# A change to a kernel

A Trainium2 kernel in raw Bass. Each change is traced through the code before it is run; then its result is given, and at the end why.

## The inputs

From the reference program:

~~~python
D_MODEL = 1024
BATCH = 1
SEQ = 512
DEPTH = 2
N_MIXERS = 2
N_POOL_LAYERS = (DEPTH + 1) // 2
N_MLA_LAYERS = DEPTH // 2
POOL_WINDOWS = (2, 4, 8, 16)
N_POOL_GROUPS = len(POOL_WINDOWS)
POOL_GROUP = D_MODEL // N_POOL_GROUPS
N_HEADS = D_MODEL // 128
QK_NOPE_DIM = 128
QK_ROPE_DIM = 64
V_HEAD_DIM = 128
Q_LORA_RANK = 3 * D_MODEL // 8
KV_LORA_RANK = D_MODEL // 8
QK_HEAD_DIM = QK_NOPE_DIM + QK_ROPE_DIM
ROPE_THETA = 10000.0
Q_BLOCK = 128
D_FF = ((8 * D_MODEL // 3 + 255) // 256) * 256
RMS_EPS = 1e-6
DEPTH_2 = 1
PLE_DIM = 256
D_MIX = D_MODEL
HEAD_DIM = 64
CONV_W = D_MIX // 4
CONV_K = 3
NSA_HEADS = 6
NSA_KV_HEADS = 2
NSA_GROUP = NSA_HEADS // NSA_KV_HEADS
NSA_W = NSA_HEADS * HEAD_DIM
NSA_KV_W = NSA_KV_HEADS * HEAD_DIM
CMP_BLOCK = 32
CMP_STRIDE = 16
SLC_BLOCK = 64
SLC_TOPK = 16
WIN = 512
FORCE_SCORE = 1e4
DIL_PAIRS = ((128, 1), (512, 4), (2048, 16))
DIL_HEADS_PER_PAIR = 2
DIL_HEADS = DIL_HEADS_PER_PAIR * len(DIL_PAIRS)
DIL_BLOCK = 128
def setup_inputs(seed=0):
    out = dict(first_inputs(seed))
    for name, value in second_inputs(seed + 1).items():
        if name != "x":
            out[name + "_2"] = value
    return out
def setup_inputs(seed=0):
    import zlib
    import numpy as np
    out = dict(_drawn_inputs(seed))
    spreads = {}
    factors = {'norm_mix': 3.482,
     'norm_ffn': 3.234,
     'norm_final': 8.878,
     'pool_scale': 3.473,
     'mla_q_norm': 8.0,
     'mla_kv_norm': 8.0,
     'conv_b_2': 78.855,
     'norm_mix_2': 5.715,
     'cmp_pe_2': 25.025,
     'p_2': 8.0,
     'cmp_w1_2': 3.026,
     'w_ple_gate_2': 8.0,
     'w_ple_proj_2': 8.0}
    for name, (base, spread) in spreads.items():
        noise = np.random.default_rng([zlib.crc32(name.encode()), seed]).standard_normal(out[name].shape)
        drawn = base * np.exp(spread * noise) if base else spread * noise
        out[name] = __import__('jax').numpy.asarray(drawn.astype(out[name].dtype))
    for name, factor in factors.items():
        out[name] = (out[name] * factor).astype(out[name].dtype)
    return out
~~~

## The kernel

This version passes the check below. Parts that the changes do not touch are left out, as marked.

~~~python
from contextlib import ExitStack
import concourse.bass as bass
from concourse import mybir
F32 = mybir.dt.float32
F32R = mybir.dt.float32r
I32 = mybir.dt.int32
ALU = mybir.AluOpType
ACT = mybir.ActivationFunctionType
AX = mybir.AxisListType
P = 128
T = 512
NB = T // P
D = 1024
KD = D // P
# ... lines 15 to 31 left out
    for name, count in (("pool", 1), ("gateup0", 22), ("down0", 16), ("mla_down", 3), ("heads", 4), ("mla_o", 4),
                        ("gateup1", 22), ("down1", 16), ("w_in", 17), ("w_out", 4), ("ple_proj", 1), ("ple_gate", 4)):
# ... lines 34 to 47 left out
def program(nc, a, out):
    ctx = ExitStack()
    with ctx:
        def sb(name, shape, dt=F32, stack=ctx):
            return stack.enter_context(nc.sbuf_tensor(name, shape, dt))
        sems = {}
        def sem(name):
            if name not in sems:
                sems[name] = ctx.enter_context(nc.semaphore(name))
            return sems[name]
# ... lines 58 to 61 left out
        def mark(name):
            engine = next(e for e, names in MARKS.items() if name in names)
            assert MARKS[engine][given[engine]] == name
            given[engine] += 1
            return sem(engine), 1
        xg_hi = sb("xg_hi", [P, KD, T], F32R)
        xg_lo = sb("xg_lo", [P, KD, T], F32R)
# ... lines 69 to 71 left out
        ident = sb("ident", [P, P])
# ... lines 73 to 75 left out
        rstd = sb("rstd", [P, T])
        root = sb("root", [P, T])
        squares = sb("squares", [P, 2, T])
        sq_sum = sb("sq_sum", [P, T])
        sq_sum2 = sb("sq_sum2", [P, T])
        ident_r = sb("ident_r", [P, P], F32R)
        causal = sb("causal", [P, P], F32R)
# ... lines 83 to 89 left out
        bank = [psum[:, i, :] for i in range(8)]
# ... lines 91 to 132 left out
        mix_mem = ExitStack()
        pn_hi = sb("pn_hi", [P, NB, (NB + 1) * P], F32R, mix_mem)
        pn_lo = sb("pn_lo", [P, NB, (NB + 1) * P], F32R, mix_mem)
        ptc_lo = sb("ptc_lo", [96, 2, T], F32R, mix_mem)
        q_st = sb("q_st", [P, 6, T], F32R, mix_mem)
        k_st = sb("k_st", [P, 4, 2, T], F32R, mix_mem)
        v_st = sb("v_st", [P, 3, 2, NB, P], F32R, mix_mem)
# ... lines 140 to 154 stand in the diff
        cpe = [x.rearrange("p a t -> p (a t)").rearrange("p (l g n) -> p l g n", l=16, g=2) for x in (du[:, 0:2, :], du[:, 6:8, :])]
        pe_rows = du[0:32, 8, 0:2 * P].rearrange("p (j e) -> p j e", j=2)
        w2_t = du[0:64, 8, 2 * P:4 * P].rearrange("p (j d e) -> p j d e", j=2, d=2)
        ptc_hi = v_st[0:96, 2, :, :, :].rearrange("p g j d -> p g (j d)")
        p_cmp = squares[:, :, :].rearrange("p a t -> p (a t)")[:, 0:768]
        pt2_hi, pt2_lo = (x[:, :, :].rearrange("p (b j) t -> p b j t", b=2) for x in (xg_hi, xg_lo))
# ... lines 161 to 164 left out
        p_tok = sb("p_tok", [P, NB, 256], stack=tail_mem)
        p_hi = sb("p_hi", [P, 2, T], F32R, tail_mem)
        p_lo = sb("p_lo", [P, 2, T], F32R, tail_mem)
# ... lines 168 to 173 left out
        QN, KN, VV, QR = 0, 2, 4, 6
# ... lines 175 to 206 left out
        for j in range(17):
            n = FIRST["w_in"] + j
            c0, w = (256 * j, 256) if j < 9 else (2194 + 256 * (j - 9), 256 if j < 16 else 128)
# ... lines 210 to 262 left out
        KINDS = (["ab"] * 2 + ["ac"] * 2 + ["ah"] * 2 + ["az"] * 2 + ["nq"] * 3 + ["kc", "vc", "ks", "vs", "kw", "vw", "gate"]
                 + ["z"] * 3 + ["dq"] * 3 + ["dk"] * 3 + ["dv"] * 3 + ["z"] * 3)
        NT = len(KINDS)
        SCRATCHED = [t for t in range(NT) if KINDS[t] in ("nq", "ks", "vs", "kw", "vw", "gate")]
        VTILES = [t for t in range(NT) if KINDS[t] in ("vs", "vw")]
        def u_dst(t):
            kind = KINDS[t]
            if t < 8:
                return br[:, t, :]
            if kind in ("kc", "vc"):
                return kcv[:, int(kind == "vc"), 0:T]
            if kind == "z":
                return br[:, t - 18 if t < 21 else 3 + t - 30, :]
            if kind[0] == "d":
                return du[:, t - 21, :]
            return squares[:, SCRATCHED.index(t) % 2, :]
# ... lines 279 to 290 left out
        NSTEP = [(h, b, i) for h in range(6) for b in range(2) for i in (3, 2, 1, 0)]
        DSTEP = ((0, 3), (0, 2), (0, 1), (0, 0), (1, 2), (1, 3), (1, 1), (1, 0))
        D_BANK = (0, 3, 0, 2, 3, 0, 3, 0)
        D_FREE = (0, 0, 1, 1, 2, 4, 5, 6)
# ... lines 295 to 302 stand in the diff
        def d_fill(x, i, n):
            at = [d_cell(*D_BLOCKS[i][b], i) for b in D_FILLS[i][n]]
# ... lines 305 to 307 left out
            return bass.AP(x, at[0], [list(x[:, 0, 0:1].ap[0])] + steps + [[1, P]])
# ... lines 309 to 314 stand in the diff
            return psum[:, :, :].rearrange("p b t -> p (b t)")[:, D_BANK[x] * T:D_BANK[x] * T + d_width(x)]
        def d_probs(x):
            return (pm[:, :, :] if x % 2 == 0 else du[:, 0:3, :]).rearrange("p a t -> p (a t)")[:, 0:d_width(x)]
        def first_fill(x):
            return sum(len(D_FILLS[i]) for _, i in DSTEP[:x])
# ... lines 320 to 325 left out
        def _(sp):
            def load(n):
                if n >= 2:
                    sp.wait_ge(lo_sem, n - 1)
                for dst, src in unit_src[n]:
                    sp.dma_start(dst, src).then_inc(raw_sem[n % 2], 16)
            sp.dma_start(x_tok[:, 0:2, :], a["x"][0].rearrange("(i p) f -> p i f", p=P)[:, 0:2]).then_inc(sem("x_loaded0"), 16)
            sp.dma_start(x_tok[:, 2:4, :], a["x"][0].rearrange("(i p) f -> p i f", p=P)[:, 2:4]).then_inc(sem("x_loaded1"), 16)
# ... lines 334 to 341 left out
            sp.dma_start(masks0[:, :], a["c_masks"][:, 0, :]).then_inc(sem("mask_loaded"), 16)
            load(0)
            for l in range(2):
# ... lines 345 to 347 left out
                up, gate, down = (a[f"ffn_w_{x}"][l] for x in ("up", "gate", "down"))
# ... lines 349 to 351 left out
                with sp.Fori(0, 11) as i:
                    for j, src in enumerate((gv, uv)):
                        n = n0 + j
                        sp.wait_ge(lo_sem, i * 2 + (n - 1))
                        sp.dma_start(tiles256(raw(n), 8), src[:, :, bass.ds(i * 256, 256)]).then_inc(raw_sem[n % 2], 16)
                n0 = FIRST[f"down{l}"]
                with sp.Fori(0, 4) as q:
                    for j, (k0, nk) in enumerate(DOWN_SPLIT):
                        n = n0 + j
                        sp.wait_ge(lo_sem, q * 4 + (n - 1))
                        sp.dma_start(tiles256(raw(n), nk), dv[:, k0:k0 + nk, bass.ds(q * 256, 256)]).then_inc(raw_sem[n % 2], 16)
            n_mix, n_out = FIRST["w_in"], FIRST["w_out"]
# ... lines 364 to 370 stand in the diff
                             (a["cmp_w2_2"][0].rearrange("j a e -> a j e"), w2_t[:, :, 0, :]),
                             (a["cmp_w2_2"][0].rearrange("j a e -> a j e"), w2_t[:, :, 1, :]),
                             *((a["cmp_w1_2"][0, j].rearrange("(l p) c -> p l c", p=P), w1_t[:, j, :, :]) for j in range(2))):
                sp.dma_start(dst, src).then_inc(sem("mix_loaded"), 16)
            for n in range(n_mix + 2, n_out + 2):
                load(n)
                if n == n_mix + 8:
                    sp.wait_ge(sem("x_normed"), KD)
                    sp.dma_start(x_away, xT[:, :, :]).then_inc(sem("x_stored"), 16)
# ... lines 380 to 386 stand in the diff
            ov = out[0].rearrange("(i p) f -> p i f", p=P)
            for o in range(2 * NB):
                i, half = divmod(o, 2)
                sp.wait_ge(sem("out_ready"), o + 1)
                sp.dma_start(ov[:, i, half * T:(half + 1) * T], out_tok[:, o % 4, :]).then_inc(sem(f"out_stored{o % 4}"), 16)
            for o in range(4):
                sp.wait_ge(sem(f"out_stored{o}"), 32)
# ... lines 394 to 424 left out
        def _(act):
# ... lines 426 to 505 left out
            def mla():
# ... lines 507 to 511 left out
                def proj(pr, what):
# ... lines 513 to 516 left out
                    if what == "us":
                        act.wait_ge(sem("proj_tmp"), pr + 1)
                        src = squares[:, 0, :]
                    else:
                        act.wait_ge(sem("proj_done"), idx + 1)
                        src = bank[idx % 2][:, :]
                    dst = rotary_q(pr)[0] if what == "us" else xg_hi[:, {"q": QN, "k": KN, "v": VV}[what[0]] + h % 2, :]
# ... lines 524 to 619 left out
                    ready = (sem("u_free"), t + 1)
# ... lines 621 to 625 left out
                        act.activation(u_dst(t), u_dst(t), ACT.Silu).then_inc(sem("z_gate"), 1)
# ... lines 627 to 650 left out
            def keys_hi(j, g):
                for e in range(2):
                    act.activation(d_keys(j, g)[0][64 * e:64 * e + 64, :], du[64 * j:64 * j + 64, 3 + g, :], ACT.Copy).then_inc(sem("dk_hi"), 1)
            def nsa():
# ... lines 655 to 665 left out
                    act.wait_ge(sem("u_free"), KINDS.index("dq") + x // 2 + 1)
# ... lines 667 to 673 left out
                        act.wait_ge(sem("n_pv"), NB * (u - 1))
                    act.activation(pn_cells(pn_hi, u, i), bank[5 + s % 2][:, 0:(i + 1) * P].rearrange("p (j q) -> p j q", q=P),
                                   ACT.Copy).then_inc(sem("n_hi"), 1)
                for s in range(len(NSTEP) + 7):
                    if s >= 6 and (s - 6) % 8 == 7:
                        h = (s - 6) // 8
                        act.wait_ge(sem("n_pv"), 8 * h + 8)
                        if h:
                            act.wait_ge(sem("n_sum"), h)
                        act.activation(root[0:64, :], bank[7][64:128, :], ACT.Copy).then_inc(sem("n_out_act"), 1)
# ... lines 684 to 687 left out
                    if s == 3:
                        for g in range(2):
                            act.wait_ge(sem("c_turned"), g + 1)
                            act.activation(ptc_hi[:, g, :], c_bank(g)[0:96, :], ACT.Copy).then_inc(sem("c_hi"), 1)
# ... lines 692 to 696 left out
                    if s in (30, 34, 46):
                        g = (30, 34, 46).index(s)
# ... lines 699 to 709 stand in the diff
                    if x >= 2:
                        act.wait_ge(sem("d_turned"), first_fill(x - 1))
                    c = slice(x % 8, x % 8 + 1)
                    act.activation(d_probs(x), d_scores(x), ACT.Exp, bias=neg_max[:, c], accum_out=row_sum[:, c]).then_inc(sem("d_exp"), 1)
                def turned_hi(x):
                    j, i = DSTEP[x]
                    for n in range(len(D_FILLS[i])):
                        f = first_fill(x) + n
                        act.wait_ge(sem("d_turned"), f + 1)
# ... lines 719 to 768 stand in the diff
                        split_hi(n_pg + m // 2 + 1)
                    act.wait_ge(sem("ple_gate_done"), m + 1)
                    if m >= 2:
                        act.wait_ge(sem("ple_dve"), 3 * (m - 2) + 1)
                    act.activation((root, rstd)[m % 2][:, :], bank[m % 4][:, :], ACT.Sigmoid).then_inc(sem("ple_act"), 1)
                    act.wait_ge(sem("ple_dve"), 3 * m + 2)
                    act.activation(squares[:, m % 2, :], xR[:, m, :], ACT.Square).then_inc(sem("ple_act"), 1)
                    act.activation(emb[:, m, :], xR[:, m, :], ACT.Copy, scale=gain("norm_final_2", m)).then_inc(sem("fin_gained"), 1)
# ... lines 777 to 780 left out
                for o in range(1, 2 * NB, 2):
# ... lines 782 to 786 left out
                    act.activation(out_tok[:, o % 4, :], bank[o % 4][:, :], ACT.Copy, scale=fin[:, 1, 2 * i:2 * i + 1]).then_inc(sem("out_ready"), 1)
# ... lines 788 to 795 left out
        def _(dve):
# ... lines 797 to 900 left out
            def mla():
# ... lines 902 to 945 left out
                def proj(pr, what):
# ... lines 947 to 962 left out
                    else:
                        src = ps
# ... lines 965 to 1014 left out
                dve.memset(sq_sum[:, :], 0.0).then_inc(*mark("attn_clear"))
                dve.wait_ge(*at("attn_clear"))
                for u in range(1, 5):
                    split_lo(FIRST["mla_o"] + u)
                    for m in (2 * u - 2, 2 * u - 1):
                        dve.wait_ge(sem("mla_o_done"), m + 1)
                        dve.tensor_tensor(xT[:, m, :], bank[m % 4][:, :], xT[:, m, :], ALU.add).then_inc(sem("attn_dve"), 1)
                        chain("attn", m, m, gain("norm_ffn", 8 + m))
            def compress(t):
                st = sem("cmp_step")
                pc = p_cmp.rearrange("p (x n) -> p x n", n=32)
                def wide(k):
                    return cst[:, k, :].rearrange("p (x o) -> p x o", o=1).to_broadcast([P, 24, 32])
                def by_head(k):
                    return cst[:, k, :].rearrange("p (g i h) -> p g i h", g=2, h=3)
                if t == 13:
                    dve.wait_ge(*at("pe_turned"))
# ... lines 1032 to 1037 stand in the diff
                        for g in range(2):
                            for par in range(2):
                                r = slice(64 * g, 64 * g + 64)
                                win = bass.AP(kcv.tensor, kcv[r, kv, par:par + 1].offset, [list(kcv[r, kv, 0:1].ap[0]), [2, 16], [16, 32]])
                                off = pe_cols[r, kv, par:32:2].rearrange("p (l o) -> p l o", o=1).to_broadcast([64, 16, 32])
                                dve.tensor_tensor(cpe[kv][64 * par:64 * par + 64, :, g, :], win, off, ALU.add).then_inc(sem("cmp_windows"), 1)
                if t == 17:
                    dve.wait_ge(sem("cmp_kv_hi"), 1)
                    dve.tensor_tensor(kc_st[:, 1, :, :].rearrange("p g n -> p (g n)"), CMP_BANKS[0][:, 0:64],
                                      kc_st[:, 0, :, :].bitcast(F32).rearrange("p g n -> p (g n)"), ALU.subtract).then_inc(sem("cmp_kv_lo"), 1)
                    dve.wait_ge(sem("cmp_kv_hi"), 2)
                    dve.tensor_tensor(vc_st[:, :, 64:128], CMP_BANKS[1][0:96, 0:P].rearrange("n (g e) -> n g e", g=2),
                                      vc_st[:, :, 0:64].bitcast(F32), ALU.subtract).then_inc(sem("cmp_kv_lo"), 1)
# ... lines 1051 to 1061 left out
                if t == 20:
# ... lines 1063 to 1071 left out
                    dve.tensor_tensor(by_head(3), by_head(2), gates[:, :, 0:18:3].rearrange("p i (g h) -> p g i h", g=2), ALU.mult).then_inc(st, 1)
                    dve.wait_ge(st, 7)
                    dve.tensor_tensor(pc, pc, wide(3), ALU.mult).then_inc(*mark("cmp_probs"))
            def w_in():
# ... lines 1076 to 1078 left out
                dve.reciprocal(rstd[:, :], root[:, :]).then_inc(*mark("ffn1_rstd"))
                dve.wait_ge(*at("ffn1_rstd"))
                dve.wait_ge(*at("inner_stat"))
                dve.tensor_tensor(sq_sum[:, :], bank[6][:, :], rstd[:, :], ALU.mult).then_inc(sem("inner_step"), 1)
                dve.wait_ge(sem("inner_step"), 1)
                dve.tensor_tensor(sq_sum[:, :], sq_sum[:, :], rstd[:, :], ALU.mult).then_inc(*mark("inner_ready"))
                dve.wait_ge(*at("inner_root"))
                dve.reciprocal(sq_sum2[:, :], root[:, :]).then_inc(sem("inner_step"), 1)
# ... lines 1087 to 1093 stand in the diff
                def conv(n):
                    c0 = 7 * n
                    tap = lambda k: gain("conv_w_2", 2 * k + n)
                    v, c, b, z = br[:, 2 + n, :], br[:, 4 + n, :], br[:, n, :], br[:, 6 + n, :]
                    dve.wait_ge(sem("u_free"), 8)
                    dve.tensor_tensor(v, v, c, ALU.mult).then_inc(cv, 1)
                    dve.wait_ge(cv, c0 + 1)
                    dve.tensor_scalar(c, v, tap(2), gain("conv_b_2", n), ALU.mult, ALU.add).then_inc(cv, 1)
                    for k in (1, 2):
                        dve.wait_ge(cv, c0 + 1 + k)
                        dve.scalar_tensor_tensor(c[:, k:T], v[:, 0:T - k], tap(2 - k), c[:, k:T], ALU.mult, ALU.add).then_inc(cv, 1)
                    dve.wait_ge(cv, c0 + 4)
                    dve.tensor_tensor(b, b, c, ALU.mult).then_inc(cv, 1)
                    dve.wait_ge(cv, c0 + 5)
                    dve.wait_ge(sem("conv_gate"), n + 1)
                    dve.tensor_tensor(z, z, b, ALU.mult).then_inc(cv, 2)
                for t in range(W_MAIN):
                    kind, dst = KINDS[t], u_dst(t)
                    dve.wait_ge(sem("u_done"), t + 1)
                    if t in SCRATCHED and SCRATCHED.index(t) >= 2:
                        last = SCRATCHED[SCRATCHED.index(t) - 2]
# ... lines 1115 to 1117 left out
                            dve.wait_ge(sem("nk_lo"), 4 + 4 * int(KINDS[last] == "kw"))
# ... lines 1119 to 1122 left out
                    dve.tensor_tensor(dst, u_bank(t)[:, :], sq_sum2[:, :], ALU.mult).then_inc(sem("u_free"), 1)
# ... lines 1124 to 1137 left out
                                                  ALU.subtract).then_inc(sem("nk_lo"), 1)
# ... lines 1139 to 1158 left out
            def add_halves(r, ps, dst, done, low, total):
                dve.tensor_tensor(total[r, :], ps[0:64, :], low[0:64, :], ALU.add).then_inc(sem("halves"), 1)
                sums[0] += 1
                dve.wait_ge(sem("halves"), sums[0])
                dve.tensor_tensor(dst, dst, total[r, :], ALU.mult).then_inc(done, 1)
            def keys_lo(j, g):
                r = slice(64 * j, 64 * j + 64)
                hi, lo = d_keys(j, g)
                dve.wait_ge(sem("dk_hi"), 6 * j + 2 * g + 2)
                for e in range(2):
                    dve.tensor_tensor(lo[64 * e:64 * e + 64, :], du[r, 3 + g, :], hi[r, :].bitcast(F32), ALU.subtract).then_inc(sem("dk_lo"), 1)
            sums = [0]
            def nsa():
                dve.wait_ge(sem("z_gate"), 3)
# ... lines 1173 to 1190 left out
                for s in range(len(NSTEP) + 7):
# ... lines 1192 to 1199 left out
                        add_halves(r, bank[7], br[r, h // 2, :], sem("n_sum"), root, sq_sum)
                    if 0 <= s - 4 < len(NSTEP):
                        turned_lo(s - 4)
                    if s == 3:
                        for g in range(2):
                            dve.wait_ge(sem("c_hi"), g + 1)
                            dve.tensor_tensor(ptc_lo[:, g, :], c_bank(g)[0:96, :], ptc_hi[:, g, :].bitcast(F32), ALU.subtract).then_inc(sem("c_lo"), 1)
                    w, step = divmod(s, 4)
                    if step == 0 and 0 < w <= NT - W_MAIN:
                        t = W_MAIN - 1 + w
                        dve.wait_ge(sem("u_done"), t + 1)
                        dve.tensor_tensor(u_dst(t), u_bank(t)[:, :], sq_sum2[:, :], ALU.mult).then_inc(sem("u_free"), 1)
                    elif s >= 7 and s % 8 in (7, 1, 2):
                        split_lo(FIRST["w_in"] + (W_MAIN + (s - 7) // 8 * 2) // 2 + 2, (7, 1, 2).index(s % 8))
                    if s >= 14 and s % 8 == 6:
                        x = (s - 14) // 8
                        r, other = slice(64 * (x % 2), 64 * (x % 2) + 64), slice(64 - 64 * (x % 2), 128 - 64 * (x % 2))
                        dve.wait_ge(sem("dq_hi"), x + 1)
                        dve.scalar_tensor_tensor(q_st[other, x, :], du[r, x // 2, :], 0.125, q_st[r, x, :].bitcast(F32),
# ... lines 1219 to 1225 stand in the diff
                    dve.tensor_reduce(neg_max[:, x % 8:x % 8 + 1], d_scores(x), AX.X, ALU.max, negate=True).then_inc(sem("d_max"), 1)
                def normalise(x):
                    c = slice(x % 8, x % 8 + 1)
# ... lines 1229 to 1232 left out
                def turned_lo(x):
                    i = DSTEP[x][1]
                    for n in range(len(D_FILLS[i])):
# ... lines 1236 to 1272 stand in the diff
                    if m % 2 == 0:
                        split_lo(n_out + m // 2 + 1)
                    dve.wait_ge(sem("w_out_done"), m + 1)
# ... lines 1276 to 1281 stand in the diff
                    dve.tensor_copy(emb[:, m, :], bank[4 + m % 2][:, :]).then_inc(sem("emb_ready"), 1)
                dve.wait_ge(sem("emb_ready"), KD)
                dve.wait_ge(*at("fin_clear"))
                pd = sem("ple_dve")
                for m in range(KD):
                    if m % 2 == 0 and m < 6:
                        split_lo(n_pg + m // 2 + 1)
                    gate = (root, rstd)[m % 2][:, :]
                    dve.wait_ge(sem("ple_act"), 2 * m + 1)
                    dve.tensor_tensor(gate, gate, emb[:, m, :], ALU.mult).then_inc(sem("ple_step"), 1)
                    dve.wait_ge(sem("ple_step"), m + 1)
                    dve.wait_ge(sem("w_out_added"), KD)
                    dve.tensor_tensor(xR[:, m, :], xR[:, m, :], gate, ALU.add).then_inc(pd, 2)
                    dve.wait_ge(sem("ple_act"), 2 * m + 2)
                    dve.wait_ge(pd, 3 * m)
                    dve.tensor_tensor(sq_sum[:, :], sq_sum[:, :], squares[:, m % 2, :], ALU.add).then_inc(pd, 1)
# ... lines 1298 to 1316 left out
        def _(pe):
# ... lines 1318 to 1495 left out
                def out(m, k0, k1):
                    wh, wl = hi_tiles(FIRST["mla_o"] + m // 2, 8)
                    c = slice(m % 2 * P, m % 2 * P + P)
                    if k0 == 0:
                        pe.wait_ge(lo_sem, FIRST["mla_o"] + m // 2 + 1)
                        if m < 2:
                            pe.wait_ge(sem("proj_ready"), 32)
                        elif m < 4:
                            pe.wait_ge(sem("att_exp"), NB * HEADS)
                        else:
                            pe.wait_ge(sem("attn_dve"), 3 * (m - 4) + 1)
                    for k in range(k0, k1):
                        pe.wait_ge(sem("att_out"), k + 1)
                        mm = triple(bank[m % 4][:, :], wh[:, k, c], wl[:, k, c], o_hi[:, k, :], o_lo[:, k, :], k == 0, k == HEADS - 1)
                    if k1 == HEADS:
                        mm.then_inc(sem("mla_o_done"), 1)
# ... lines 1512 to 1561 left out
                        pe.wait_ge(sem("u_free"), t - 3)
# ... lines 1563 to 1570 left out
                        pe.wait_ge(sem("u_free"), t)
# ... lines 1572 to 1589 left out
            def nsa():
                def scores(s):
# ... lines 1592 to 1594 left out
                        pe.wait_ge(sem("nk_lo"), 8)
                        pe.wait_ge(sem("u_free"), W_MAIN)
                    if s >= 3:
                        pe.wait_ge(sem("n_exp"), s - 2)
                    for part in range(2):
                        pe.matmul(o, q_st[:, h, i * P:(i + 1) * P], k_st[:, 2 * b + h // 3, part, 0:(i + 1) * P], start=part == 0, stop=False,
                                  skip_group_check=True)
# ... lines 1602 to 1614 left out
                def values(s):
# ... lines 1616 to 1619 left out
                        pe.wait_ge(*(sem("n_sum"), h) if h else (sem("c_lo"), 2))
# ... lines 1621 to 1623 left out
                    for part, pt in enumerate((pn_hi, pn_lo)):
                        mm = pe.matmul(o[:, i * P:T], v_st[:, b, g, i, :], pn_row(pt, u, i), start=False, stop=s % 8 == 7 and part == 1,
                                       skip_group_check=True)
                    mm.then_inc(sem("n_pv"), 1)
# ... lines 1628 to 1632 left out
                        pe.wait_ge(sem("u_free"), t - 1)
# ... lines 1634 to 1659 left out
            def dilated():
                def scores(x):
# ... lines 1662 to 1667 stand in the diff
                    else:
                        pe.wait_ge(sem("d_exp"), D_FREE[x])
                    pe.wait_ge(sem("dq_lo"), 5 + j)
                    pe.wait_ge(sem("dk_lo"), 6 * j + 6)
                    o, blocks = d_scores(x), D_BLOCKS[i]
                    n = 0
                    while n < len(blocks):
                        g, kb = blocks[n]
                        run = next((m for m in range(n, len(blocks)) if blocks[m][0] != g), len(blocks)) - n
                        for part, k in enumerate(d_keys(j, g)):
# ... lines 1678 to 1686 stand in the diff
                    pe.wait_ge(sem("d_probs"), x + 1)
                    for n, fill in enumerate(D_FILLS[i]):
                        f = first_fill(x) + n
                        if f >= 2:
                            pe.wait_ge(sem("d_lo"), f - 1)
                        if x == 4:
                            pe.wait_ge(sem("d_out"), 3)
                        for m, b in enumerate(fill):
# ... lines 1695 to 1725 stand in the diff
                        values(0)
                    if x >= 1:
                        turn(x - 1)
# ... lines 1729 to 1739 stand in the diff
                    pe.wait_ge(lo_sem, n + 1)
                    if m >= 4:
# ... lines 1742 to 1747 stand in the diff
                for m in range(KD):
                    if m >= 2:
                        pe.wait_ge(sem("emb_ready"), m - 1)
                    for k in range(2):
                        mm = triple(bank[4 + m % 2][:, :], wh[:, k, m * P:(m + 1) * P], wl[:, k, m * P:(m + 1) * P], p_hi[:, k, :], p_lo[:, k, :], k == 0, k == 1)
# ... lines 1753 to 1782 left out
def constants():
# ... lines 1784 to 1793 left out
    lane = np.arange(P)
# ... lines 1795 to 1804 stand in the diff
    c["c_cvalid"] = np.ascontiguousarray((tok[:, :, 0] >= 31).astype(np.float32))
    c["c_masks"] = np.ascontiguousarray(np.stack([np.where(m, 0.0, NEG) for m in ok], 1).astype(np.float32))
# ... lines 1807 to 1822 left out
~~~

## The check

Each version is built for the chip and then run in the instruction-level simulator with its race detector on. The run must end, and the outputs must be finite and agree with the reference within bounds. A version can fail by a data race, a semaphore race, a deadlock, NaN or inf, wrong values, a read of memory that it has not written, or a refusal by the build. The simulator fills memory that was never written with NaN and refuses most reads of bytes that still belong to an earlier tile.

## Change 1, to the kernel above

~~~diff
--- before.py
+++ after.py
@@ -140,15 +140,15 @@
         br = sb("br", [P, 8, T], stack=mix_mem)
         du = sb("du", [P, 9, T], stack=mix_mem)
         pm = sb("pm", [P, 4, T], stack=mix_mem)
-        dmask = sb("dmask", [P, 5, P], F32R, mix_mem)
+        dmask = sb("dmask", [P, 2, 5, P], F32R, mix_mem)
         cmask = sb("cmask", [P, NB, 32], stack=mix_mem)
         cvalid = sb("cvalid", [P, NB], stack=mix_mem)
-        gates = sb("gates", [P, NB, 32], stack=mix_mem)
+        gates = rstd[:, 0:NB * 32].rearrange("p (i c) -> p i c", c=32)
         kc_st = sb("kc_st", [P, 2, 2, 32], F32R, mix_mem)
         vc_st = sb("vc_st", [96, 2, P], F32R, mix_mem)
-        cst = sb("cst", [P, 4, 24], stack=mix_mem)
-        pe_cols = sb("pe_cols", [P, 2, 32], stack=mix_mem)
-        h1 = sb("h1", [64, 64 + 2 * 96], stack=mix_mem)
+        cst = rstd[:, 128:224].rearrange("p (n c) -> p n c", c=24)
+        pe_cols = rstd[:, 256:320].rearrange("p (j l) -> p j l", j=2)
+        h1 = sq_sum[0:64, 0:64 + 2 * 96]
         mix_mem.close()
         kcv = pm[:, 0:3, :].rearrange("p a t -> p (a t)")[:, 0:2 * 528].rearrange("p (a t) -> p a t", a=2)
         w1_t = du[:, 2:6, :].rearrange("p a t -> p (a t)").rearrange("p (j l c) -> p j l c", j=2, c=64)
@@ -295,8 +295,9 @@
         D_BLOCKS = {3: [(1, k) for k in range(4)] + [(2, k) for k in range(4)] + [(0, 2), (0, 3)],
                     2: [(1, 0), (1, 1), (1, 2), (0, 1), (2, 0), (2, 1), (2, 2), (0, 2)],
                     1: [(1, 0), (1, 1), (2, 0), (2, 1), (0, 0), (0, 1)],
-                    0: [(1, 0), (0, 0), (2, 0)]}
-        D_FILLS = {3: ((0, 1, 2, 3), (4, 5, 6, 7), (8, 9)), 2: ((0, 1, 2), (4, 5, 6), (3, 7)), 1: ((0, 1, 2, 3), (4, 5)), 0: ((0, 1, 2),)}
+                    0: [(1, 0), (2, 0), (0, 0)]}
+        D_FILLS = {3: ((0, 1, 2, 3), (4, 5, 6, 7), (8, 9)), 2: ((0, 1, 2), (4, 5, 6), (3, 7)), 1: ((0, 1, 2, 3), (4, 5)), 0: ((0, 2, 1),)}
+        D_ORDER = (1, 0, 2)
         D_OUT = ((bank[7], bank[5], bank[6]), (bank[7], bank[3], bank[4]))
         def d_cell(g, kb, i):
             return ((g - 1) * NB + kb) * T + i * P if g else (kb // 2 * NB + 2 + kb % 2) * T + (i - kb) * P
@@ -309,6 +310,13 @@
         def d_turned(i, n, f):
             ps = bank[5 + f % 2][:, 0:len(D_FILLS[i][n]) * P]
             return ps.rearrange("p (a b q) -> p a b q", a=2, q=P) if i == 1 and n == 0 else ps.rearrange("p (a q) -> p a q", q=P)
+        def d_masks(i):
+            rows = dmask[:, :, :, :].rearrange("p g m c -> p (g m) c")
+            far_and_diagonal = dmask[:, :, 4, :]
+            return {3: ((0, 4, rows[:, 0:4, :]), (4, 4, rows[:, 5:9, :]), (8, 2, far_and_diagonal)),
+                    2: ((0, 4, rows[:, 1:5, :]), (4, 4, rows[:, 6:10, :])),
+                    1: ((0, 4, dmask[:, :, 2:4, :]), (4, 2, far_and_diagonal)),
+                    0: ((0, 2, dmask[:, :, 3, :]), (2, 1, rows[:, 9, :]))}[i]
         def d_width(x):
             return len(D_BLOCKS[DSTEP[x][1]]) * P
         def d_scores(x):
@@ -364,7 +372,7 @@
             for n in range(n_mix, n_mix + 2):
                 load(n)
             sp.wait_ge(sem("down1_done"), 32)
-            for src, dst in ((a["c_masks"][:, 1:6, :], du[:, 0:2, :].rearrange("p a t -> p (a t)")[:, 0:5 * P].rearrange("p (m c) -> p m c", c=P)),
+            for src, dst in ((a["c_masks"][:, 1:7, :], du[:, 0:2, :].rearrange("p a t -> p (a t)")[:, 0:6 * P].rearrange("p (m c) -> p m c", c=P)),
                              (a["c_cmask"], cmask[:, :, :]), (a["c_cvalid"], cvalid[:, :]),
                              (a["cmp_pe_2"][0].rearrange("j l e -> l j e"), pe_rows[:, :, 0:64]),
                              (a["cmp_pe_2"][0].rearrange("j l e -> l j e"), pe_rows[:, :, 64:128]),
@@ -380,7 +388,7 @@
             sp.wait_ge(sem("x_stored"), 16)
             sp.wait_ge(sem("d_scored"), len(DSTEP))
             sp.dma_start(xR[:, :, :], x_away).then_inc(sem("x_back"), 16)
-            sp.wait_ge(sem("d_out"), 6)
+            sp.wait_ge(sem("d_gated"), 3)
             sp.dma_start(p_tok[:, :, :], a["p_2"][0, 0].rearrange("(i p) f -> p i f", p=P)).then_inc(sem("p_loaded"), 16)
             for n in range(n_out + 2, UNITS):
                 load(n)
@@ -699,11 +707,6 @@
                         act.wait_ge(sem("n_scored"), (24, 24, 44)[g])
                         act.wait_ge(sem("u_free"), KINDS.index("dk") + g + 1)
                         keys_hi(0, g)
-                act.preload_act_table(ACT.Silu)
-                for t in range(NT - 3, NT):
-                    act.wait_ge(sem("u_free"), t + 1)
-                    act.activation(u_dst(t), u_dst(t), ACT.Silu).then_inc(sem("z_gate"), 1)
-                act.preload_act_table(ACT.Exp)
             def dilated():
                 def softmax_exp(x):
                     act.wait_ge(sem("d_max"), x + 1)
@@ -719,50 +722,64 @@
                         if j:
                             act.wait_ge(sem("d_pv"), 3)
                         act.activation(d_fill(xg_hi, i, n), d_turned(i, n, f), ACT.Copy).then_inc(sem("d_hi"), 1)
-                def out(j):
-                    for g in range(3):
-                        n = 3 * j + g
-                        act.wait_ge(sem("d_pv"), n + 1)
-                        if n >= 2:
-                            act.wait_ge(sem("d_out"), n - 1)
-                        act.activation((root, rstd)[n % 2][0:64, :], D_OUT[j][g][64:128, :], ACT.Copy).then_inc(sem("d_out_act"), 1)
+                def out(n):
+                    j, g = n // 3, D_ORDER[n % 3]
+                    act.wait_ge(sem("d_pv"), n + 1)
+                    if n >= 2:
+                        act.wait_ge(sem("d_out"), n - 1)
+                    act.activation((root, rstd)[n % 2][0:64, :], D_OUT[j][g][64:128, :], ACT.Copy).then_inc(sem("d_out_act"), 1)
+                def v_hi(g):
+                    act.wait_ge(sem("dv_turned"), g + 1)
+                    act.activation(v_st[:, g, :, :, 0:64], bank[5 + g % 2][:, :].rearrange("p (j h d) -> p h j d", h=2, d=64), ACT.Copy)\
+                       .then_inc(sem("dv_hi"), 1)
+                def y_hi(f):
+                    act.activation(xg_hi[:, f, :], br[:, (f + 6) % 8, :], ACT.Copy).then_inc(sem("y_hi"), 1)
+                v_hi(0)
+                v_hi(1)
                 for x in range(len(DSTEP) + 2):
                     if x < len(DSTEP):
                         softmax_exp(x)
-                    if x == 0:
-                        for g in range(3):
-                            act.wait_ge(sem("dv_turned"), g + 1)
-                            act.activation(v_st[:, g, :, :, 0:64], bank[5 + g % 2][:, :].rearrange("p (j h d) -> p h j d", h=2, d=64), ACT.Copy)\
-                               .then_inc(sem("dv_hi"), 1)
+                    if x == 1:
+                        v_hi(2)
                     if x == 5:
-                        out(0)
+                        for n in range(3):
+                            out(n)
                     if 0 <= x - 1 < len(DSTEP):
                         turned_hi(x - 1)
+                    if x == 0:
+                        act.wait_ge(sem("n_pv"), len(NSTEP))
+                        keys_hi(1, 0)
                     if x == 1:
-                        act.wait_ge(sem("n_pv"), len(NSTEP))
-                        for g in range(3):
-                            keys_hi(1, g)
-                out(1)
+                        keys_hi(1, 1)
+                        keys_hi(1, 2)
+                act.preload_act_table(ACT.Silu)
+                for t in range(NT - 3, NT):
+                    act.wait_ge(sem("u_free"), t + 1)
+                    act.activation(u_dst(t), u_dst(t), ACT.Silu).then_inc(sem("z_gate"), 1)
+                act.wait_ge(sem("conv_step"), 14)
+                out(3)
+                for f in (0, 1):
+                    y_hi(f)
+                act.wait_ge(sem("n_sum"), 6)
+                out(4)
+                for f in (2, 3):
+                    y_hi(f)
+                out(5)
+                y_hi(4)
+                for f in (5, 6, 7):
+                    act.wait_ge(sem("d_gated"), (2, 1, 3)[f - 5])
+                    y_hi(f)
             def tail():
                 n_out, n_pp, n_pg = FIRST["w_out"], FIRST["ple_proj"], FIRST["ple_gate"]
                 act.preload_act_table(ACT.Sigmoid)
-                for f in range(KD):
-                    if f == 0:
-                        act.wait_ge(sem("conv_step"), 14)
-                        act.wait_ge(sem("d_pv"), 6)
-                    elif f == 2:
-                        act.wait_ge(sem("n_sum"), 6)
-                    elif f >= 5:
-                        act.wait_ge(sem("d_out"), f - 1)
-                    act.activation(xg_hi[:, f, :], br[:, (f + 6) % 8, :], ACT.Copy).then_inc(sem("y_hi"), 1)
-                for j in range(2):
-                    act.wait_ge(sem("p_turned"), j + 1)
-                    act.activation(p_hi[:, j, :], bank[5 + j][:, :], ACT.Copy).then_inc(sem("p_hi_ready"), 1)
                 for m in range(KD):
                     if m % 2 == 0:
                         split_hi(n_out + m // 2 + 1)
                     act.wait_ge(sem("w_out_added"), m + 1)
                     act.activation(xs_hi[:, m, :], xR[:, m, :], ACT.Copy).then_inc(sem("xs_hi_ready"), 1)
+                    if m in (4, 5):
+                        act.wait_ge(sem("p_turned"), m - 3)
+                        act.activation(p_hi[:, m - 4, :], bank[m + 1][:, :], ACT.Copy).then_inc(sem("p_hi_ready"), 1)
                 split_hi(n_pg)
                 for m in range(KD):
                     if m % 2 == 0 and m < 6:
@@ -1032,6 +1049,7 @@
                     dve.tensor_copy(pe_cols[:, :, :].rearrange("p j l -> p (j l)"), bank[6][:, 0:64]).then_inc(*mark("pe_kept"))
                     dve.wait_ge(*at("pe_kept"))
                     dve.wait_ge(*at("kcv_padded"))
+                    dve.wait_ge(sem("dmask_far"), 1)
                     dve.wait_ge(*at("dmask_ready"))
                     dve.wait_ge(sem("u_free"), KINDS.index("vc") + 1)
                     for kv in range(2):
@@ -1087,7 +1105,9 @@
                 dve.wait_ge(sem("inner_step"), 2)
                 dve.tensor_tensor(sq_sum2[:, :], sq_sum2[:, :], rstd[:, :], ALU.mult).then_inc(sem("inner_step"), 1)
                 dve.wait_ge(sem("mix_loaded"), 9 * 16)
-                dve.tensor_copy(dmask[:, :, :].rearrange("p m c -> p (m c)"), du[:, 0:2, :].rearrange("p a t -> p (a t)")[:, 0:5 * P]).then_inc(*mark("dmask_ready"))
+                masks = du[:, 0:2, :].rearrange("p a t -> p (a t)")[:, 0:6 * P].rearrange("p (g m c) -> p g m c", g=2, c=P)
+                dve.tensor_copy(dmask[:, :, 0:3, :], masks[:, :, 0:1, :].to_broadcast([P, 2, 3, P])).then_inc(sem("dmask_far"), 1)
+                dve.tensor_copy(dmask[:, :, 3:5, :], masks[:, :, 1:3, :]).then_inc(*mark("dmask_ready"))
                 dve.memset(kcv[:, :, T:528], 0.0).then_inc(*mark("kcv_padded"))
                 dve.wait_ge(sem("inner_step"), 3)
                 cv = sem("conv_step")
@@ -1219,7 +1239,6 @@
                                                  ALU.mult, ALU.subtract).then_inc(sem("dq_lo"), 1)
                     if s in (31, 35, 47):
                         keys_lo(0, (31, 35, 47).index(s))
-                dve.wait_ge(sem("z_gate"), 6)
             def dilated():
                 def row_max(x):
                     dve.wait_ge(sem("d_scored"), x + 1)
@@ -1236,37 +1255,57 @@
                         f = first_fill(x) + n
                         dve.wait_ge(sem("d_hi"), f + 1)
                         dve.tensor_tensor(d_fill(xg_lo, i, n), d_turned(i, n, f), d_fill(xg_hi, i, n).bitcast(F32), ALU.subtract).then_inc(sem("d_lo"), 1)
-                def out(j):
-                    for g in range(3):
-                        n, r = 3 * j + g, slice(64 * j, 64 * j + 64)
-                        dve.wait_ge(sem("d_out_act"), n + 1)
-                        add_halves(r, D_OUT[j][g], br[r, 3 + g, :], sem("d_out"), (root, rstd)[n % 2], (sq_sum, sq_sum2)[n % 2])
+                D_SUM = (squares[:, 0, :], squares[:, 1, :], sq_sum2[:, :])
+                def out(n):
+                    j, g = n // 3, D_ORDER[n % 3]
+                    dve.wait_ge(sem("d_out_act"), n + 1)
+                    dve.tensor_tensor(D_SUM[g][64 * j:64 * j + 64, :], D_OUT[j][g][0:64, :], (root, rstd)[n % 2][0:64, :], ALU.add).then_inc(sem("d_out"), 1)
+                def gate(n):
+                    g = D_ORDER[n]
+                    dve.wait_ge(sem("d_out"), 4 + n)
+                    dve.wait_ge(sem("z_gate"), 4 + g)
+                    dve.tensor_tensor(br[:, 3 + g, :], br[:, 3 + g, :], D_SUM[g], ALU.mult).then_inc(sem("d_gated"), 1)
+                def v_lo(g):
+                    dve.wait_ge(sem("dv_hi"), g + 1)
+                    dve.tensor_tensor(v_st[:, g, :, :, 64:128], bank[5 + g % 2][:, :].rearrange("p (j h d) -> p h j d", h=2, d=64),
+                                      v_st[:, g, :, :, 0:64].bitcast(F32), ALU.subtract).then_inc(sem("dv_lo"), 1)
+                def y_lo(f):
+                    dve.wait_ge(sem("y_hi"), f + 1)
+                    dve.tensor_tensor(xg_lo[:, f, :], br[:, (f + 6) % 8, :], xg_hi[:, f, :].bitcast(F32), ALU.subtract).then_inc(sem("y_lo"), 1)
                 for x in range(len(DSTEP) + 2):
                     if x < len(DSTEP):
                         row_max(x)
                     if x == 0:
-                        for g in range(3):
-                            dve.wait_ge(sem("dv_hi"), g + 1)
-                            dve.tensor_tensor(v_st[:, g, :, :, 64:128], bank[5 + g % 2][:, :].rearrange("p (j h d) -> p h j d", h=2, d=64),
-                                              v_st[:, g, :, :, 0:64].bitcast(F32), ALU.subtract).then_inc(sem("dv_lo"), 1)
+                        v_lo(0)
+                        v_lo(1)
                     if 0 <= x - 1 < len(DSTEP):
                         normalise(x - 1)
+                    if x == 1:
+                        v_lo(2)
+                        keys_lo(1, 0)
                     if 0 <= x - 2 < len(DSTEP):
                         turned_lo(x - 2)
                     if x == 2:
-                        for g in range(3):
-                            keys_lo(1, g)
+                        keys_lo(1, 1)
+                        keys_lo(1, 2)
                     if x == 5:
-                        out(0)
-                out(1)
+                        for n in range(3):
+                            out(n)
+                out(3)
+                y_lo(0)
+                y_lo(1)
+                gate(0)
+                out(4)
+                y_lo(2)
+                y_lo(3)
+                gate(1)
+                out(5)
+                y_lo(4)
+                gate(2)
+                for f in (5, 6, 7):
+                    y_lo(f)
             def tail():
                 n_out, n_pp, n_pg = FIRST["w_out"], FIRST["ple_proj"], FIRST["ple_gate"]
-                for f in range(KD):
-                    dve.wait_ge(sem("y_hi"), f + 1)
-                    dve.tensor_tensor(xg_lo[:, f, :], br[:, (f + 6) % 8, :], xg_hi[:, f, :].bitcast(F32), ALU.subtract).then_inc(sem("y_lo"), 1)
-                for j in range(2):
-                    dve.wait_ge(sem("p_hi_ready"), j + 1)
-                    dve.tensor_tensor(p_lo[:, j, :], bank[5 + j][:, :], p_hi[:, j, :].bitcast(F32), ALU.subtract).then_inc(sem("p_lo_ready"), 1)
                 dve.memset(sq_sum[:, :], 0.0).then_inc(*mark("fin_clear"))
                 dve.wait_ge(sem("x_back"), 16)
                 for m in range(KD):
@@ -1276,6 +1315,9 @@
                     dve.tensor_tensor(xR[:, m, :], bank[m % 4][:, :], xR[:, m, :], ALU.add).then_inc(sem("w_out_added"), 1)
                     dve.wait_ge(sem("xs_hi_ready"), m + 1)
                     dve.tensor_tensor(xs_lo[:, m, :], xR[:, m, :], xs_hi[:, m, :].bitcast(F32), ALU.subtract).then_inc(sem("xs_lo_ready"), 1)
+                    if m in (4, 5):
+                        dve.wait_ge(sem("p_hi_ready"), m - 3)
+                        dve.tensor_tensor(p_lo[:, m - 4, :], bank[m + 1][:, :], p_hi[:, m - 4, :].bitcast(F32), ALU.subtract).then_inc(sem("p_lo_ready"), 1)
                 split_lo(n_pg)
                 for m in range(KD):
                     dve.wait_ge(sem("ple_proj_done"), m + 1)
@@ -1662,6 +1704,7 @@
                     j, i = DSTEP[x]
                     if x == 0:
                         pe.wait_ge(sem("n_exp"), len(NSTEP))
+                        pe.wait_ge(sem("dmask_far"), 1)
                         pe.wait_ge(*at("dmask_ready"))
                     elif x == 1:
                         pe.wait_ge(sem("u_free"), NT)
@@ -1678,9 +1721,8 @@
                             pe.matmul(o[:, n * P:(n + run) * P], q_st[:, 2 * g + j, i * P:(i + 1) * P], k[:, kb * P:(kb + run) * P],
                                       start=part == 0 and n * P % T == 0, stop=False, skip_group_check=True)
                         n += run
-                    for n, (g, kb) in enumerate(blocks):
-                        mask = dmask[:, (0, 1, 3)[g], :] if kb < i else causal[:, :] if g == 0 else dmask[:, 2 * g, :]
-                        mm = pe.matmul(o[:, n * P:(n + 1) * P], ident_r[:, :], mask, start=False, stop=True, skip_group_check=True)
+                    for n, count, mask in d_masks(i):
+                        mm = pe.matmul(o[:, n * P:(n + count) * P], ident_r[:, :], mask, start=False, stop=True, skip_group_check=True)
                     mm.then_inc(sem("d_scored"), 1)
                 def turn(x):
                     i = DSTEP[x][1]
@@ -1695,31 +1737,37 @@
                             mm = pe.transpose(bank[5 + f % 2][:, m * P:(m + 1) * P], d_probs(x)[:, b * P:(b + 1) * P], ident[:, :])
                         mm.then_inc(sem("d_turned"), 1)
                 def values(j):
-                    pe.wait_ge(sem("d_lo"), first_fill(4 * j + 4))
+                    pe.wait_ge(sem("d_lo"), first_fill(7 if j else 4))
                     pe.wait_ge(sem("n_sum"), 6)
                     if j:
                         pe.wait_ge(sem("d_out"), 3)
                         pe.wait_ge(sem("d_exp"), len(DSTEP))
-                    for g in range(3):
-                        for kb in range(NB):
-                            last = min(kb + 1, NB - 1) if g == 0 else NB - 1
-                            c0, c1 = d_cell(g, kb, kb), d_cell(g, kb, last) + P
-                            for part, pt in enumerate((xg_hi, xg_lo)):
-                                mm = pe.matmul(D_OUT[j][g][:, kb * P:(last + 1) * P], v_st[:, g, j, kb, :],
-                                               pt[:, :, :].rearrange("p a t -> p (a t)")[:, c0:c1], start=kb == 0 and part == 0,
-                                               stop=kb == NB - 1 and part == 1, skip_group_check=True)
-                        mm.then_inc(sem("d_pv"), 1)
+                    a, b, c = D_ORDER
+                    for n, (g, kb) in enumerate([(g, kb) for g in (a, b) for kb in (3, 2, 1)] + [(a, 0), (b, 0)] + [(c, kb) for kb in (3, 2, 1, 0)]):
+                        if j and n == 6:
+                            pe.wait_ge(sem("d_lo"), first_fill(8))
+                        last = min(kb + 1, NB - 1) if g == 0 else NB - 1
+                        c0, c1 = d_cell(g, kb, kb), d_cell(g, kb, last) + P
+                        for part, pt in enumerate((xg_hi, xg_lo)):
+                            mm = pe.matmul(D_OUT[j][g][:, kb * P:(last + 1) * P], v_st[:, g, j, kb, :],
+                                           pt[:, :, :].rearrange("p a t -> p (a t)")[:, c0:c1], start=kb == NB - 1 and part == 0,
+                                           stop=kb == 0 and part == 1, skip_group_check=True)
+                        if kb == 0:
+                            mm.then_inc(sem("d_pv"), 1)
                 scores(0)
                 pe.wait_ge(sem("n_lo"), len(NSTEP))
-                for g in range(3):
-                    if g == 2:
-                        pe.wait_ge(sem("dv_lo"), 1)
+                def turn_values(g):
                     for j in range(NB):
                         mm = pe.transpose(bank[5 + g % 2][:, j * P:(j + 1) * P], du[:, 6 + g, j * P:(j + 1) * P], ident[:, :])
                     mm.then_inc(sem("dv_turned"), 1)
+                turn_values(0)
+                turn_values(1)
                 for x in range(len(DSTEP) + 1):
                     if x + 1 < len(DSTEP):
                         scores(x + 1)
+                    if x == 0:
+                        pe.wait_ge(sem("dv_lo"), 1)
+                        turn_values(2)
                     if x == 1:
                         pe.wait_ge(sem("dv_lo"), 3)
                     if x == 5:
@@ -1729,11 +1777,6 @@
                 values(1)
             def tail():
                 n_out, n_pp, n_pg = FIRST["w_out"], FIRST["ple_proj"], FIRST["ple_gate"]
-                pe.wait_ge(sem("p_loaded"), 16)
-                for j in range(2):
-                    for i in range(NB):
-                        mm = pe.transpose(bank[5 + j][:, i * P:(i + 1) * P], p_tok[:, i, j * P:(j + 1) * P], ident[:, :])
-                    mm.then_inc(sem("p_turned"), 1)
                 pe.wait_ge(sem("d_exp"), len(DSTEP))
                 for m in range(KD):
                     n = n_out + m // 2
@@ -1742,6 +1785,11 @@
                         pe.wait_ge(sem("w_out_added"), m - 3)
                     before = (lambda k: pe.wait_ge(sem("y_lo"), k + 1)) if m == 0 else None
                     chunk(bank[m % 4][:, :], n, 8, m % 2, xg_hi, xg_lo, before=before).then_inc(sem("w_out_done"), 1)
+                    if m in (3, 4):
+                        pe.wait_ge(sem("p_loaded"), 16)
+                        for i in range(NB):
+                            mm = pe.transpose(bank[m + 2][:, i * P:(i + 1) * P], p_tok[:, i, (m - 3) * P:(m - 2) * P], ident[:, :])
+                        mm.then_inc(sem("p_turned"), 1)
                 pe.wait_ge(lo_sem, n_pp + 1)
                 pe.wait_ge(sem("p_lo_ready"), 2)
                 wh, wl = (w[:, n_pp % 2, :].rearrange("p (k c) -> p k c", k=2) for w in (w_hi, w_lo))
@@ -1795,10 +1843,10 @@
     inv = 1.0 / (np.float32(10000.0) ** (np.arange(0, ROPE, 2, dtype=np.float32) / np.float32(ROPE)))
     c["c_rope"] = np.stack([inv[lane % 32], np.where(lane % 64 < 32, -1.0, 1.0)], 1).astype(np.float32)
     q, k = np.arange(P)[:, None], np.arange(P)[None, :]
-    ok = [k <= q, k >= q]
-    for dil in (4, 16):
+    ok = [k <= q]
+    for dil, near in ((4, k >= q), (16, k <= q)):
         same = (q - k) % dil == 0
-        ok += [same, same & (k <= q)]
+        ok += [same, same & (k <= q), near]
     n = np.arange(32)[None, None, :]
     tok = P * np.arange(NB)[None, :, None] + np.arange(P)[:, None, None]
     c["c_cmask"] = np.where((16 * n + 31 <= tok) & (n < 31), 0.0, NEG).astype(np.float32)
~~~

### Trace

1. Hunks in diff order.
 - Memory: `dmask` becomes [P,2,5,P]. `gates`, `cst` and `pe_cols` become views of `rstd`; `h1` becomes a view of `sq_sum`.
 - Tables: the i=0 blocks and fill are reordered; `D_ORDER` and `d_masks` are new.
 - SP: the mask load takes 6 rows; the `p_tok` load waits on `d_gated`.
 - ACT: the last three Silus move from nsa to after the dilated loop. `out(n)`, `v_hi`, `y_hi` and `keys_hi` are rescheduled, and the p split moves into the w_out loop.
 - DVE: two dmask copies. `z_gate` 6 is dropped, sums go to `D_SUM`, and `gate`, `v_lo`, `y_lo` and the p_lo work are rescheduled.
 - PE: masks are batched, `values` is reordered from kb 3 down, `turn_values` is split, and the p transposes move behind chunks 3 and 4.
 - Constants: seven masks.

2. Do the views overlap? `gates` takes rstd columns 0..127, `cst` 128..223, `pe_cols` 256..319: disjoint. `h1` takes 256 columns of sq_sum rows 0..63. The last printed norm read of rstd is the `sq_sum2` product, and `dve.wait_ge(sem("inner_step"), 3)` stands before the u loop, so pe_cols comes later than that read. sq_sum's last norm reader is the root, covered by `at("inner_root")`. The writers of gates and h1 are left out; they need u tiles, which follow on DVE. The next rstd writer is ACT `out(1)`, behind `d_pv` 2, which is behind `n_sum` 6 and all nsa probabilities. The next sq_sum writer is nsa's `add_halves`, behind `n_pv`, after compress.

3. Space: dmask grows 2560 B; the removed tensors give back 512+384+256+1024 = 2176 B. The net is +384 B per partition. The total cannot be formed from the printed lines. br, du and pm keep their offsets; only the mix_mem tensors after dmask shift.

4. Masks. The constants are now [k<=q], same4, same4 causal, k>=q, same16, same16 causal, k<=q. Rows 1:7 fill 768 of the 1024 columns in du[:,0:2]. The nine DMAs still match `9 * 16`. dmask[g] = same, same, same, diagonal, near.
 - i=3: blocks (1,0..3) get rows 0:4, (2,0..3) get rows 5:9, and (0,2),(0,3) get k>=q then k<=q.
 - i=2: rows 1:5 give same, same, diagonal, k>=q for (0,1). Rows 6:10 end with k<=q for (0,2).
 - i=1: slots 2:4 of both groups, then the near pair.
 - i=0: slot 3 of both groups for (1,0),(2,0), then row 9, k<=q, for (0,0).
 All match, and each matmul starts at n=0, 4, 8 or 2 and stays inside one 512-column bank, within the Trainium skill's PSUM rule of one bank per matmul. Both copies are awaited by PE and before cpe overwrites du.

5. Fill for i=0: (0,2,1) now names cells (1,0),(0,0),(2,0) at 0, 1024, 2048: even steps, the same cells as before. Score runs: i=0 starts the bank at n=0 only, and later blocks find clear bits and overwrite.

6. Value turns. PE writes banks 5 and 6 after `n_lo` 48, then bank 5 again behind `dv_lo` 1, which follows ACT's and DVE's reads of it. turn(0) stands behind `dv_lo` 3. Could ACT, DVE and PE lock? ACT: v_hi 0, 1, exp(0), keys_hi(1,0), exp(1), v_hi(2), turned_hi(0). DVE: row_max(0), v_lo 0, 1, row_max(1), normalise(0), v_lo(2), keys_lo(1,0). PE: scores(1), turn_values(2), scores(2) needing `d_exp` 1, then `dv_lo` 3. Each wait points to earlier work. keys_lo(1,0) needs `dk_hi` 8, which keys_hi(1,0) gives. `d_keys` is defined in left-out lines; ACT's `n_pv` 48 wait still stands before its write.

7. `values`. The list is (1,3),(1,2),(1,1),(0,3),(0,2),(0,1),(1,0),(0,0), then group 2. The start flag is on kb=3, part 0. By the Trainium skill's PSUM page it clears the bits of the whole bank in the written quadrants; M is 128. kb=2 then overwrites column block 2 and adds to block 3, element by element. Groups 1 and 0 interleave in different banks. Does waiting only for `first_fill(7)` = 17 miss cells? kb>=1 reads only i>=1, which are x=4,5,6. `first_fill(8)` = 18 is awaited at n=6, before any kb=0.

8. When may y overwrite xg? Group 1 lives in slots 0..3, group 0 in 2,3,6,7, group 2 in 4..7. `out(3)` waits `d_pv` 4 (group 1 done), then y_hi writes 0 and 1, read by group 1 alone. `out(4)` waits 5, then slots 2,3 are free. `out(5)` waits 6, then 4..7. The xg_lo writes follow `y_hi`. Matmuls complete in program order per the skill's TensorE page, so the order holds.

9. Sums and gates. D_SUM uses squares[0], squares[1] and sq_sum2. sq_sum2's last u-tile read is DVE's own, in nsa; p_cmp and the scratch tiles ended earlier. The root/rstd slot is reused behind `d_out` n-1. gate(n) waits `d_out` 4+n, so both halves exist, and `z_gate` 4+g matches tiles 30+g in br[3+g]. br[3],[4],[5] are ready at gates 2,1,3, exactly `(2, 1, 3)[f - 5]`. The conv tiles need 14 = 7+7. ACT out(5) needs `d_out` 4, given by out(3); y_hi(5) needs `d_gated` 2, before DVE needs y_hi 6. No cycle. The operands of each add are one PSUM and one SBUF; gate's two SBUF inputs both start at partition 0.

10. Turned banks. D_OUT[0] uses 5 and 6; turn(4) waits `d_out` 3, now signalled by the add, which is DVE's only read and follows ACT's copy. D_OUT[1] uses 7, 3, 4: bank 7 behind `d_out` 3, banks 3 and 4 behind `d_exp` 8.

11. Silu removed from nsa: the table stays Exp into dilated, since only Copies intervene; Silu is preloaded later, then Sigmoid in tail. The dropped `z_gate` 6 wait is replaced in `gate`.

12. Tail. Chunk 0 takes `y_lo` up to 8, so all outs are over before bank 3 is written. The p transposes go to banks 5 (m=3) and 6 (m=4). ACT and DVE read bank m+1 at m=4,5, namely 5 and 6, with `p_turned` 1,2. `ple_proj` writes 4 and 5 behind `p_lo_ready` 2. SP's load of p_tok needs `d_gated` 3, which needs nothing from SP's later loads. p_tok was already loadable before y read br, and `d_gated` 3 is later than `d_out` 6, so it meets nothing new.

13. Python names: `a, b, c` in `values` are local and no input is read there. A multi-dimensional mask against a flat output has the same element count; the builder's shape rule is not printed.

14. No fault is found. The riskiest new access is y_hi over xg while values(1) still runs, closed by `act.wait_ge(sem("d_pv"), n + 1)` together with the group order. Remaining doubt lies in the hidden users of gates, cst and h1, and in space. The forecast is a pass.

Verdict before the run: it passes the check (chance of passing: 83 in 100).

### Result

The version passed the check.

## Why change 1 passed

A near version failed with a data race:

~~~text
RaceCondition: Single-core race (core 0)
WRITE(squares) without proper synchronization with prior op READ(squares) which is DVE instruction #679, but this WRITE is only synchronized with DVE instructions through #677.
Prior Instruction I-3062 : DVE TensorTensor out=[dt.float32r@k_st_set+262656:[[4096, 64], [1, 512]]] in=[dt.float32@squares_set+512:[[1024, 64], [1, 512]], dt.float32@k_st_set:[[4096, 64], [1, 512]]] op=AluOpType.subtract  update:S[nk_lo]++1
Current Instruction I-3067 : DVE TensorCopy wait:S[tensor_mark]>=8 out=[dt.float32@squares_set+768:[[1024, 128], [1, 64]]] in=[dt.float32@psum_set+3072:[[4096, 128], [1, 64]]]  update:S[vector_mark]++1
~~~

From that version to this one:

~~~diff
--- before.py
+++ after.py
@@ -144,10 +144,10 @@
         cmask = sb("cmask", [P, NB, 32], stack=mix_mem)
         cvalid = sb("cvalid", [P, NB], stack=mix_mem)
-        gates = squares[:, 1, 0:NB * 32].rearrange("p (i c) -> p i c", c=32)
+        gates = rstd[:, 0:NB * 32].rearrange("p (i c) -> p i c", c=32)
         kc_st = sb("kc_st", [P, 2, 2, 32], F32R, mix_mem)
         vc_st = sb("vc_st", [96, 2, P], F32R, mix_mem)
-        cst = squares[:, 1, 128:224].rearrange("p (n c) -> p n c", c=24)
-        pe_cols = squares[:, 1, 256:320].rearrange("p (j l) -> p j l", j=2)
-        h1 = squares[0:64, 0, 0:64 + 2 * 96]
+        cst = rstd[:, 128:224].rearrange("p (n c) -> p n c", c=24)
+        pe_cols = rstd[:, 256:320].rearrange("p (j l) -> p j l", j=2)
+        h1 = sq_sum[0:64, 0:64 + 2 * 96]
         mix_mem.close()
         kcv = pm[:, 0:3, :].rearrange("p a t -> p (a t)")[:, 0:2 * 528].rearrange("p (a t) -> p a t", a=2)
@@ -1738,5 +1738,5 @@
                         mm.then_inc(sem("d_turned"), 1)
                 def values(j):
-                    pe.wait_ge(sem("d_lo"), first_fill(4 * j + 3))
+                    pe.wait_ge(sem("d_lo"), first_fill(7 if j else 4))
                     pe.wait_ge(sem("n_sum"), 6)
                     if j:
@@ -1745,6 +1745,6 @@
                     a, b, c = D_ORDER
                     for n, (g, kb) in enumerate([(g, kb) for g in (a, b) for kb in (3, 2, 1)] + [(a, 0), (b, 0)] + [(c, kb) for kb in (3, 2, 1, 0)]):
-                        if n == 6:
-                            pe.wait_ge(sem("d_lo"), first_fill(4 * j + 4))
+                        if j and n == 6:
+                            pe.wait_ge(sem("d_lo"), first_fill(8))
                         last = min(kb + 1, NB - 1) if g == 0 else NB - 1
                         c0, c1 = d_cell(g, kb, kb), d_cell(g, kb, last) + P
~~~

The easiest place to break is the new home of `pe_cols`, `gates`, `cst` and `h1`. `pe_cols` is written at t = 13 from `bank[6]`. In `rstd`, the last printed norm read is the product that brings `inner_step` to 3, and `dve.wait_ge(sem("inner_step"), 3)` stands before the u loop. The next printed write of `rstd` is ACT's `out(1)`, behind `d_pv` 2. `h1` in `sq_sum` is likewise free once `at("inner_root")` is met.

The near version put `pe_cols` at `squares[:, 1, 256:320]`. `SCRATCHED` is 8, 9, 10, 13, 14, 15, 16, 17, so tile 13 (`ks`) also uses slot 1. The message names exactly that pair: I-3062 reads `squares_set+512`, 512 wide, and raises `nk_lo`; I-3067 writes 64 columns at `squares_set+768` = 512 + 256. The write waits on `tensor_mark` and is synchronized with DVE only through #677, while the read is #679. The deciding rule is the message's: a later DVE write to the same bytes needs a wait or an explicit drain that covers the earlier DVE read. Moving the view to `rstd` removes the shared bytes.

The two `values` edits only delay the first half: `first_fill(3)` is 8, `first_fill(4)` is 9. For `j` = 1 the waits stay 17 and 18.

On a chip. No chip run of this version is shown, and a pass in the simulator leaves that open.

The trace in hindsight. The forecast was right. Step 2 decided it: it checked each view in `rstd` and `sq_sum` against the last printed norm read and the next writer. Recounted: 2560 − 2176 = 384 B; 768 mask columns; fills 9, 17 and 18; `dk_hi` 8. Step 2 rested on left-out writers of `gates` and `h1`, step 6 on the left-out `d_keys`, and step 12 on the unprinted place of `p_tok`. The pass settles, for the simulator, the space total, the builder's acceptance of multi-dimensional masks against a flat output, and the hidden users of the views.

To carry over. When a small tensor becomes a view of a scratch buffer, list every tile that rotates through that slot, and check that a wait covers each earlier read before the view's first write, even when both are on DVE.
